# A change to a kernel

A Trainium2 kernel in raw Bass. Each change is traced through the code before it is run; then its result is given, and at the end why.

## The inputs

From the reference program:

~~~python
D_MODEL = 1024
BATCH = 1
SEQ = 512
DEPTH = 2
P_DIM = 256
D_FF = 2816
ML_HEADS = 4
ML_QK_DIM = 64
ML_V_DIM = 128
ML_CHUNK = 64
SW_Q_HEADS = 8
SW_KV_HEADS = 2
SW_HEAD_DIM = 64
WINDOW = 128
REL_BUCKETS = 32
REL_MAX_DIST = 128
EPS = 1e-6
ML_QK_W = ML_HEADS * ML_QK_DIM
ML_V_W = ML_HEADS * ML_V_DIM
SW_Q_W = SW_Q_HEADS * SW_HEAD_DIM
SW_KV_W = SW_KV_HEADS * SW_HEAD_DIM
SPLITS = (ML_QK_W, ML_QK_W, ML_V_W, ML_V_W, ML_HEADS, ML_HEADS, SW_Q_W, SW_KV_W, SW_KV_W, D_MODEL, D_MODEL)
D_IN = 2 * ML_QK_W + 2 * ML_V_W + 2 * ML_HEADS + SW_Q_W + 2 * SW_KV_W + 2 * D_MODEL
CHUNK = 128
D_MIX = D_MODEL
GMLP_HEADS = 4
GMLP_HEAD_DIM = 64
GMLP_W = GMLP_HEADS * GMLP_HEAD_DIM
SSD_HEADS = 6
SSD_HEAD_DIM = 64
SSD_W = SSD_HEADS * SSD_HEAD_DIM
SSD_GROUPS = 2
SSD_STATE = 64
SSD_CONV = 4
SSD_XBC = SSD_W + 2 * SSD_GROUPS * SSD_STATE
MLA_HEADS = 6
MLA_NOPE = 64
MLA_ROPE = 32
MLA_V = 64
MLA_W = MLA_HEADS * MLA_V
MLA_Q_RANK = 384
MLA_KV_RANK = 256
ROPE_BASE = 10000.0
def setup_inputs(seed=0):
    out = dict(first_inputs(seed))
    for name, value in second_inputs(seed + 1).items():
        if name != "x":
            out[name + "_2"] = value
    return out
def setup_inputs(seed=0):
    import zlib
    import numpy as np
    out = dict(_drawn_inputs(seed))
    spreads = {}
    factors = {'b_igate': 64.0,
     'q_norm': 6.9,
     'k_norm': 5.016,
     'sinks': 8.0,
     'ple_norm': 3.348,
     'norm_mix_g_2': 3.145,
     'gmlp_v_norm_g_2': 8.0,
     'gmlp_b_s_2': 8.0,
     'ssd_conv_b_2': 3.773,
     'ssd_norm_g_2': 18.49,
     'mla_q_norm_g_2': 8.0,
     'mla_kv_norm_g_2': 8.0,
     'norm_mlp_g_2': 2.956,
     'final_norm_g_2': 7.833,
     'ssd_d_2': 8.0}
    for name, (base, spread) in spreads.items():
        noise = np.random.default_rng([zlib.crc32(name.encode()), seed]).standard_normal(out[name].shape)
        drawn = base * np.exp(spread * noise) if base else spread * noise
        out[name] = __import__('jax').numpy.asarray(drawn.astype(out[name].dtype))
    for name, factor in factors.items():
        out[name] = (out[name] * factor).astype(out[name].dtype)
    return out
~~~

## The kernel

This version passes the check below. Parts that the changes do not touch are left out, as marked.

~~~python
from contextlib import ExitStack
import concourse.bass as bass
from concourse import mybir
F32 = mybir.dt.float32
F32R = mybir.dt.float32r
ALU = mybir.AluOpType
ACT = mybir.ActivationFunctionType
AX = mybir.AxisListType
P = 128
S = 512
D = 1024
KT = D // P
NT = S // P
# ... lines 14 to 31 left out
MLA_D = 96
# ... lines 33 to 51 left out
C_IDENT, C_ROT, C_DUP0, C_DUP1, C_MQS, C_MSQ, C_TRI, C_BACK = [P * n for n in range(8)]
C_SEL = C_ROT + MLA_D
CONSTS = 8 * P
# ... lines 55 to 65 left out
def at(layer, per_layer, const, i=None, step=0):
    e = const if layer is None else layer * per_layer + const
    return e if i is None else e + i * step
def program(nc, a):
    ctx = ExitStack()
    with ctx:
        cursor = [16512]
        def place(name, shape, dt=F32, offset=None):
            size = 4
            for n in shape[1:]:
                size *= n
            if offset is None:
                offset = cursor[0]
                cursor[0] += (size + 31) // 32 * 32
            return nc.alloc_sbuf_tensor_at(name, shape, dt, offset=offset)
        def sem(name):
            return ctx.enter_context(nc.semaphore(name))
        par2 = place("par2", [P, R2])
        p2 = place("p2", [P, 2 * R2 + KT])
        first_gains = place("first_gains", [P, 5 * KT])
        small = place("small", [P, 64])
        g_first = small[:, 48:48 + KT]
        d_skip_now = place("d_skip_now", [P, 3])
        dt_now = place("dt_now", [SSD_H, 2])
        b_gate_now = place("b_gate_now", [ML_H, 2])
        sinks_now = place("sinks_now", [P, SW_H])
        bs_now = place("bs_now", [4, P], offset=cursor[0])
        p1 = place("p1", [P, 2 * R1])
        par1 = place("par1", [P, R1])
        assert cursor[0] <= 9 * 2048, cursor[0]
        cursor[0] = 9 * 2048
        x_sb = place("x_sb", [P, KT, S])
        xh = place("xh", [P, KT, S], F32R)
        xl = place("xl", [P, KT, S], F32R)
        raw = [place(f"raw{n}", [P, SLAB]) for n in range(RAW_SLOTS)]
        wh = [place(f"wh{n}", [P, SLAB], F32R) for n in range(SPLIT_SLOTS)]
        wl = [place(f"wl{n}", [P, SLAB], F32R) for n in range(SPLIT_SLOTS)]
        tmp_all = place("tmp_all", [P, 4, S])
        tmp = [tmp_all[:, n, :] for n in range(4)]
        rstd = place("rstd", [P, S])
        acc = place("acc", [P, S])
        var = place("var", [P, S])
        const = place("const", [P, CONSTS])
        ones = place("ones", [P, P])
        union = cursor[0]
        gate_h = place("gate_h", [P, KT, 8], F32R)
        gate_l = place("gate_l", [P, KT, 8], F32R)
        gate_raw = place("gate_raw", [P, KT, 8])
        sel4 = place("sel4", [ML_H, P])
        a_col = place("a_col", [P, NT, SSD_H], offset=union + 1024)
        dt_col = place("dt_col", [P, NT, SSD_H], offset=union + 1024 + 96)
        c_col = place("c_col", [P, NT, ML_H])
        assert cursor[0] <= 63 * 2048 and union + 1280 <= cursor[0]
        cursor[0] = 63 * 2048
        bias_at = cursor[0]
        bias = place("bias", [P, SW_H, 2 * P])
        rope = place("rope", [MLA_D, 2, S], offset=bias_at)
        region = cursor[0]
        assert region % 2048 == 0
        def at_kb(name, kb, shape, dt=F32):
            return place(name, shape, dt, offset=region + int(kb * 1024))
# ... lines 127 to 135 left out
        toep = place("toep", [P, TOEP], offset=bias_at)
# ... lines 137 to 157 left out
        ml = at_kb("ml", 0, [P, KT, S], F32R)
        gate_sg = at_kb("gate_sg", 0, [P, KT, S])
        p_tok = at_kb("p_tok", 16, [P, NT, 2 * P])
        pth = at_kb("pth", 20, [P, 2, S], F32R)
        ptl = at_kb("ptl", 24, [P, 2, S], F32R)
        proj2 = at_kb("proj2", 0, [P, 18, S])
        q96 = at_kb("q96", 0, [MLA_D, MLA_H, S])
        k96 = at_kb("k96", 12, [MLA_D, MLA_H, S])
        conv = at_kb("conv", 36, [P, 5, S])
        xs_tok = at_kb("xs_tok", 46, [P, NT, 384])
        v_tok = at_kb("v_tok", 46, [P, NT, 384])
        cqh = at_kb("cqh", 52, [P, 3, S], F32R)
        cql = at_kb("cql", 58, [P, 3, S], F32R)
        ckh = at_kb("ckh", 64, [P, 2, S], F32R)
        ckl = at_kb("ckl", 68, [P, 2, S], F32R)
        gv_sq = at_kb("gv_sq", 72, [P, 2, S])
        gv_tok = at_kb("gv_tok", 76, [P, NT, 2 * P])
        ws_t = at_kb("ws_t", 80, [P, 4, P])
        ws_raw = at_kb("ws_raw", 82, [P, 4, P])
        cb = at_kb("cb", 72, [P, 1280])
        sd_w = at_kb("sd_w", 77, [P, 1280])
        sd_p = at_kb("sd_p", 82, [P, 1280])
        y_sq = at_kb("y_sq", 77, [P, 3, S])
        c_sq = at_kb("c_sq", 14, [P, 5, S])
        k_rot = at_kb("k_rot", 26, [P, S])
        rot_sin = at_kb("rot_sin", 28, [P, S])
        v_ft = at_kb("v_ft", 30, [P, 2, S])
        prob = at_kb("prob", 60, [P, 4, S])
        prob_t = [at_kb(f"prob_t{n}", kb, [P, NT, S]) for n, kb in ((0, 72), (1, 52))]
        y_sb = at_kb("y_sb", 16, [P, KT, S])
        out_tok = at_kb("out_tok", 32, [P, NT, D])
        assert region + 88 * 1024 <= nc.sbuf_usable_end, (region + 88 * 1024, nc.sbuf_usable_end)
        ident = const[:, C_IDENT:C_IDENT + P]
        dup = [const[:, c:c + P] for c in (C_DUP0, C_DUP1)]
        mask_qs = const[:, C_MQS:C_MQS + P]
        mask_sq = const[:, C_MSQ:C_MSQ + P]
        rot96 = const[0:MLA_D, C_ROT:C_ROT + MLA_D]
        tri_st = const[:, C_TRI:C_TRI + P]
        bank = [ctx.enter_context(nc.psum_tensor(f"bank{n}", [P, S], F32)) for n in range(4)]
        mb = ctx.enter_context(nc.psum_tensor("mb", [P, 4, S], F32))
        B4, B5, B6, B7 = (mb[:, n, :] for n in range(4))
        scratch = nc.dram_tensor("toeplitz_rows", [SW_H, P, TOEP], F32, kind="Internal").ap()
        names = """split_done slab_used hi_ready tile_ready tile_evacuated setup_first setup_const setup_rows setup_rel
# ... lines 201 to 212 left out
            c_squared c_ss c_inv c_rs c_bc c_scaled c_split rope_landed small_landed rot_psum rot_read rot_done
# ... lines 214 to 219 left out
        def tiles_out(B, L, t, i=None, step=0):
            return at(L, B.tiles, B.base_tile + t + 1 + TILE_BANKS, i, step)
        def tiles_in(B, L, t, i=None, step=0):
# ... lines 223 to 229 left out
        def _(sp):
            def load(B, L, n, view, src, i=None, step=0):
                need = sp.lower_val(at(L, B.slabs, B.base_slab + n + 1, i, step))
                sp.dma_start(view(raw[n % RAW_SLOTS]), src).wait_op(s.split_done, need, "sem-ge")\
# ... lines 234 to 236 left out
            def cols(w, L, c0, width, i=None, step=0):
                c = c0 if i is None else i * step + c0
                sl = slice(c0, c0 + width) if i is None else bass.ds(c, width)
                return w[bass.ds(L, 1), :, sl].rearrange("l (k p) c -> p (l k) c", p=P)
            def rows2c(w, L, r0, c0, i=None, step=0):
                sl = slice(r0, r0 + 2 * P) if i is None else bass.ds(i * step + r0, 2 * P)
                return w[bass.ds(L, 1), sl, c0:c0 + S].rearrange("l (k p) c -> p (l k) c", p=P)
            sp.dma_start(ident, a["const_pack"][:, C_IDENT:C_IDENT + P]).then_inc(s.setup_first, 16)
            for t in range(NT):
                sp.dma_start(x_tok[:, t, :], a["x"][0, t * P:(t + 1) * P, :]).then_inc(x_landed[t], 16)
            def ffn(L, wi, wo, n):
                with sp.Fori(0, FT // 2) as i:
# ... lines 249 to 252 left out
                for half in range(2):
                    n0 = n + 2 * FT + half * (FT // 2)
                    with sp.Fori(0, 2) as i:
# ... lines 256 to 259 left out
            with sp.Fori(0, 2) as L:
                ffn(L, a["ffn1_wi"], a["ffn1_wo"], S_FFN1)
                sp.wait_ge(s.toep_out, 16)
                need = sp.lower_val(tiles_out(Block1, L, T_FFN1 + 43))
                sp.dma_start(bias[:], bass.AP(scratch.tensor, P - 1, [[TOEP - 1, P], [P * TOEP, SW_H], [1, 2 * P]]))\
                  .wait_op(s.tile_evacuated, need, "sem-ge").then_inc(s.toep_in, 16)
                with nc.allow_non_contiguous_dma("eight columns and parameters of a few bytes"):
                    need = sp.lower_val(L + 1)
                    sp.dma_start(gate_raw[:], cols(a["w_in"], L, GATE_COL, 8)).wait_op(s.gate_split, need, "sem-ge")\
                      .then_inc(s.gate_landed, 16)
                    for c, name in ((0, "b_igate"), (1, "b_fgate")):
                        sp.dma_start(b_gate_now[:, c:c + 1], a[name][bass.ds(L, 1), :].rearrange("l h -> h l"))\
                          .then_inc(s.small_landed, 16)
                sp.dma_start(sinks_now[:], a["sinks"][bass.ds(L, 1), :].to_broadcast([P, SW_H])).then_inc(s.small_landed, 16)
                with sp.Fori(0, 3) as i:
# ... lines 275 to 278 left out
                with sp.Fori(0, 4) as i:
# ... lines 280 to 284 left out
                with sp.Fori(0, 2) as i:
# ... lines 286 to 288 left out
                for j in range(KT):
                    if j == 5:
                        need = sp.lower_val(tiles_out(Block1, L, T_FFN2 + 51))
                        sp.dma_start(p_tok[:], a["p"][bass.ds(L, 1), 0].rearrange("l (t p) c -> p (l t) c", p=P))\
                          .wait_op(s.tile_evacuated, need, "sem-ge").then_inc(s.p_landed, 16)
                    load(Block1, L, S_PLE + j, as3(KT, P), cols(a["w_ple_gate"], L, j * P, P))
                for d in range(2):
                    load(Block1, L, S_PLE + 8 + d, as3(2, S), cols(a["w_ple"], L, d * S, S))
            sp.wait_ge(s.lg_read, 16)
            sp.dma_start(rope[:], a["rope_pack"]).then_inc(s.rope_landed, 16)
            with sp.Fori(0, 2) as L:
                B = Block2
                w_in = a["w_in_2"]
                view = lambda c0, c1: (lambda r: r[:, 0:KT * MLA_D].rearrange("p (k c) -> p k c", k=KT)[:, :, c0:c1])
                for u, tile in enumerate(ORDER2):
                    if u == 4:
                        need = sp.lower_val(at(L, B.tiles, B.base_tile + TILE_BANKS))
                        sp.dma_start(ws_raw[:], a["gmlp_w_s_2"][bass.ds(L, 1)].rearrange("l h t s -> t (l h) s"))\
                          .wait_op(s.tile_evacuated, need, "sem-ge").then_inc(s.ws_landed, 16)
                        sp.dma_start(bs_now[:], a["gmlp_b_s_2"][bass.ds(L, 1)].rearrange("l h t -> (l h) t"))\
                          .then_inc(s.small_landed, 16)
                        with nc.allow_non_contiguous_dma("parameters of a few bytes"):
                            for c, name in ((0, "ssd_dt_bias_2"), (1, "ssd_a_log_2")):
                                sp.dma_start(dt_now[:, c:c + 1], a[name][bass.ds(L, 1), :].rearrange("l h -> h l"))\
                                  .then_inc(s.small_landed, 16)
                            for half in range(2):
                                skip = a["ssd_d_2"][bass.ds(L, 1), :].rearrange("l (i two) -> l two i", two=2)[:, half, :]
                                sp.dma_start(d_skip_now[half * 64:half * 64 + 64], skip.to_broadcast([64, 3]))\
                                  .then_inc(s.small_landed, 16)
                    if u == U_DT:
                        with nc.allow_non_contiguous_dma("six columns"):
                            load(B, L, S2_IN + u, view(0, SSD_H), cols(w_in, L, DT_COL, SSD_H))
                            sp.dma_start(view(64, MLA_D)(raw[(S2_IN + u) % RAW_SLOTS]), cols(w_in, L, KR_COL, 32))\
                              .then_inc(s.kr_landed, 16)
                    else:
                        c0 = tile * P if tile < 12 else CQ_COL + (tile - 13) * P
                        load(B, L, S2_IN + u, as3(KT, P), cols(w_in, L, c0, P))
                for u in range(3):
                    load(B, L, S2_QB + u, as3(3, 2 * MLA_D), cols(a["mla_w_qb_2"], L, u * 2 * MLA_D, 2 * MLA_D))
                for u in range(3):
                    load(B, L, S2_KVB + u, as3(2, 2 * P), cols(a["mla_w_kvb_2"], L, u * 2 * P, 2 * P))
                with sp.Fori(0, 2) as i:
                    for j in range(4):
                        load(B, L, S2_OUT + j, as3(KT, P), cols(a["w_out_2"], L, j * P, P, i, 4 * P), i, 4)
                for half in range(2):
                    n0 = S2_MLP + half * 2 * HALF2
                    with sp.Fori(0, HALF2 // 4) as i:
# ... lines 336 to 338 left out
                    for dh in range(2):
                        with sp.Fori(0, 2) as i:
# ... lines 341 to 343 left out
            for t in range(NT):
                sp.wait_ge(s.fin_copied, 2 * t + 2)
                sp.dma_start(a["out"][0, t * P:(t + 1) * P, :], out_tok[:, t, :]).then_inc(s.stored, 16)
            sp.wait_ge(s.stored, 16 * NT)
        @block.gpsimd
        def _(gp):
# ... lines 350 to 358 left out
            gp.tensor_copy(rel_wide[:], rel[:, :, None].to_broadcast([33, SW_H, TOEP_REP])).then_inc(s.consts_ready, 1)
# ... lines 360 to 366 left out
        def _(pe):
# ... lines 368 to 424 left out
            def turn(out, in_, k=P):
                if k == P:
                    return pe.transpose(out, in_, ident)
                return pe.matmul(out, in_, const[0:k, C_IDENT:C_IDENT + k], start=True, stop=True)
            x_banks = [b[:] for b in bank] + [B4, B5, B6, B7]
# ... lines 430 to 446 left out
            pe.matmul(B5[:, 0:TOEP], rel_wide[:].rearrange("k h r -> k (h r)"), onehot[:], start=True, stop=True)\
# ... lines 448 to 479 left out
            def mlstm(L):
# ... lines 481 to 483 left out
                for g, out in ((0, B4), (1, B5)):
# ... lines 485 to 489 left out
                for t in range(NT):
                    if t >= 2:
                        pe.wait_ge(s.v_copied, at(L, 5, t - 1))
                    for j in range(4):
                        last = turn(mb[:, 2 + t % 2, j * P:(j + 1) * P], proj[:, 4 + j, t * P:(t + 1) * P])
# ... lines 495 to 498 left out
                for t in range(NT):
                    last = turn(B5[:, ML_H * t:ML_H * t + ML_H], ml_rows[5][:, t * P:(t + 1) * P], ML_H)
# ... lines 501 to 503 left out
                def minus_m(h):
                    if h:
                        pe.wait_ge(s.p_ready, at(L, 16, 4 * h))
                    if h < ML_H:
                        lhs, rhs = const[0:ML_H, C_IDENT + h:C_IDENT + h + 1].to_broadcast([ML_H, P]), acc[0:ML_H, :]
# ... lines 509 to 514 left out
                for h in range(ML_H):
                    tile, half = h // 2, 64 * (h % 2)
                    def scores(j):
# ... lines 518 to 525 left out
                        pe.matmul(mb[:, 1 - j % 2, 0:S - j * P], proj[half:half + 64, 2 + tile, j * P:(j + 1) * P],
# ... lines 527 to 548 left out
                for h in range(ML_H):
                    last = pe.matmul(B5[32 * h:32 * h + 32, :], ones[:, 0:32], tmp[h][:], start=True, stop=True)
# ... lines 551 to 568 left out
            def branch(L, n, t, h, l, ds=(0, 1)):
                for d in ds:
                    unit(Block1, L, n, t + d, h, l, kts=4, c0=d * P, pitch=2 * P, new=d == 0)
            def swa(L):
                pe.wait_ge(s.qk_squared, at(L, 1, 1))
                for u in range(5):
# ... lines 575 to 577 left out
                    last = pe.matmul(out, const[:, C_SEL:C_SEL + 32], qk_sq[:, u, :], start=True, stop=True)
# ... lines 579 to 583 left out
                for h in range(ML_H):
                    pe.matmul(mb[:, h, :], const[:, C_IDENT + 32 * h:C_IDENT + 32 * h + 1].to_broadcast([P, P]), acc[:],
                              start=True, stop=True).then_inc(s.ml_bc, 1)
                pe.wait_ge(s.qk_rs, at(L, 1, 1))
                for u in range(5):
# ... lines 589 to 594 left out
                    pe.matmul(mb[:, u % 4, :], const[r:r + 32, C_BACK:C_BACK + P], src, start=True, stop=True)\
# ... lines 596 to 598 left out
                for g in range(SW_KV):
                    last = pe.matmul(mb[:, 2 + g, :], dup[g], proj[:, 16, :], start=True, stop=True)
                last.then_inc(s.kk_psum, 1)
                for t in range(NT):
                    last = turn(B5[:, t * P:(t + 1) * P], proj[:, 17, t * P:(t + 1) * P])
# ... lines 604 to 606 left out
                def logits(b):
# ... lines 608 to 611 left out
                    for i in range(SW_G):
                        h = g * SW_G + i
                        half = 64 * (h % 2)
                        out = mb[:, i % 2, (i // 2) * 2 * P + lo:(i // 2) * 2 * P + 2 * P]
# ... lines 616 to 619 left out
                for b in range(8):
# ... lines 621 to 635 left out
                    for side in sides:
                        for i in range(SW_G):
                            last = turn(mb[:, 2 + side, i * P:(i + 1) * P], lg[:, b % 2, i, side * P:(side + 1) * P])
# ... lines 639 to 658 left out
            def ple(L):
# ... lines 660 to 664 left out
                for k in range(2):
                    for t in range(NT):
                        last = turn(mb[:, k, t * P:(t + 1) * P], p_tok[:, t, k * P:(k + 1) * P])
# ... lines 668 to 686 left out
            def more_in2(L, u):
                wide = MLA_D if u == U_DT else P
                unit(Block2, L, S2_IN + u, T2_IN + u, xh, xl, width=wide, pitch=wide)
# ... lines 690 to 692 left out
            def gmlp(L):
                for u in range(4, 6):
                    more_in2(L, u)
# ... lines 696 to 699 left out
                last.then_inc(s.gv_ss, 1)
                pe.wait_ge(s.ws_landed, at(L, 16, 16))
                for h in range(4):
                    last = turn(B7[:, h * P:(h + 1) * P], ws_raw[:, h, :])
                last.then_inc(s.ws_turned, 1)
                for u in range(6, 8):
                    more_in2(L, u)
                pe.wait_ge(s.gv_normed, at(L, 1, 1))
                for t in range(NT):
                    for k in range(2):
                        o = (t % 2) * 2 * P + k * P
                        last = turn(mb[:, 1 + t // 2, o:o + P], proj2[:, 2 + k, t * P:(t + 1) * P])
                last.then_inc(s.gv_turned, 1)
                for u in range(8, 10):
                    more_in2(L, u)
                pe.wait_ge(s.gv_copied, at(L, 1, 1))
                pe.wait_ge(s.ws_copied, at(L, 1, 1))
                pe.wait_ge(s.small_landed, at(L, 5 * 16, 2 * 3 * 16 + 5 * 16))
                for k in range(2):
                    for c in range(NT):
                        for par in range(2):
                            h = 2 * k + par
                            out = mb[64 * par:64 * par + 64, k, c * P:(c + 1) * P]
                            pe.matmul(out, gv_tok[:, c, h * 64:h * 64 + 64], ws_t[:, h, :], start=True, stop=False)
                            last = pe.matmul(out, const[0:4, C_IDENT + h:C_IDENT + h + 1].to_broadcast([4, 64]),
                                             bs_now[:], start=False, stop=True)
                last.then_inc(s.gm_psum, 1)
            def ssd(L):
                more_in2(L, U_Z)
                pe.wait_ge(s.conv_silu, at(L, 1, 1))
                pe.wait_ge(s.gm_done, at(L, 1, 1))
                for t in range(NT):
                    for k in range(3):
                        last = turn(mb[:, t, k * P:(k + 1) * P], conv[:, k, t * P:(t + 1) * P])
                last.then_inc(s.xs_turned, 1)
                more_in2(L, U_Z + 1)
                pe.wait_ge(s.dt_rows_done, at(L, 1, 1))
                pe.wait_ge(s.xs_copied, at(L, 1, 1))
                for t in range(NT):
                    turn(B5[:, t * SSD_H:(t + 1) * SSD_H], acc[0:SSD_H, t * P:(t + 1) * P], SSD_H)
                    last = turn(B5[:, 64 + t * SSD_H:64 + (t + 1) * SSD_H], var[0:SSD_H, t * P:(t + 1) * P], SSD_H)
                last.then_inc(s.dcol_turned, 1)
                def products(g):
                    for j in range(NT):
                        c = 4 * g + j
# ... lines 745 to 750 left out
                        pe.matmul(mb[:, 1 + j % 2, 0:S - j * P], conv[64 * g:64 * g + 64, 3, j * P:(j + 1) * P],
                                  conv[64 * g:64 * g + 64, 4, j * P:S], start=True, stop=True).then_inc(s.cb_ready, 1)
                def decays(h):
                    if h:
                        pe.wait_ge(s.abc_copied, at(L, SSD_H, h))
                    pe.matmul(B4, const[0:SSD_H, C_IDENT + h:C_IDENT + h + 1].to_broadcast([SSD_H, P]), acc[0:SSD_H, :],
                              start=True, stop=True).then_inc(s.abc_ready, 1)
                decays(0)
                more_in2(L, U_Z + 2)
                more_in2(L, U_C)
                for h in range(SSD_H):
# ... lines 762 to 766 left out
                    if h < 4:
                        more_in2(L, U_C + 1 + h)
                    else:
                        if h == 4:
                            pe.wait_ge(s.c_squared, at(L, 1, 1))
                            pe.wait_ge(s.cb_copied, at(L, 8, 8))
                            for k in range(3):
                                pe.matmul(B5[0:64, :], ones[:, 0:64], c_sq[:, k, :], start=k == 0, stop=k == 2)
                            for k in range(2):
                                last = pe.matmul(B5[64:P, :], ones[:, 0:64], c_sq[:, 3 + k, :], start=k == 0, stop=k == 1)
# ... lines 777 to 780 left out
                    if h == SSD_H - 1:
                        pe.wait_ge(s.c_rs, at(L, 1, 1))
                        pe.wait_ge(s.abc_copied, at(L, SSD_H, SSD_H))
                        for g in range(2):
                            last = pe.matmul(mb[:, g, :], const[:, C_IDENT + 64 * g:C_IDENT + 64 * g + 1].to_broadcast([P, P]),
                                             tmp[2][:], start=True, stop=True)
                        last.then_inc(s.c_bc, 1)
                    out = mb[half:half + 64, 2 + tile % 2, :]
# ... lines 789 to 796 left out
            def mla(L):
# ... lines 798 to 802 left out
                pe.matmul(B5[0:MLA_D, :], rot96, proj2[0:MLA_D, 12, :], start=True, stop=True).then_inc(s.rot_psum, 1)
# ... lines 804 to 814 left out
                for g in range(2):
                    last = pe.matmul(mb[:, 2 + g, :], const[:, C_IDENT + 64 * g:C_IDENT + 64 * g + 1].to_broadcast([P, P]),
                                     tmp[0][:], start=True, stop=True)
                last.then_inc(s.y_bc, 1)
                for h in range(MLA_H):
# ... lines 820 to 824 left out
                    pe.wait_ge(s.rot_read, at(L, 1 + MLA_H, max(1, h)))
                    pe.matmul(mb[0:MLA_D, 2 + (h + 1) % 2, :], rot96, q96[:, h, :], start=True, stop=True)\
# ... lines 827 to 830 left out
                    for t in range(NT):
                        last = pe.matmul(mb[:, h % 2, t * 64:(t + 1) * 64], v_ft[64:P, h % 2, t * P:(t + 1) * P],
                                         const[64:P, C_IDENT + 64:C_IDENT + P], start=True, stop=True)
# ... lines 834 to 845 left out
                def turned(c):
# ... lines 847 to 850 left out
                    for j in range(n + 1):
                        last = turn(mb[:, c % 2, j * P:(j + 1) * P], prob[:, c % 4, j * P:(j + 1) * P])
                    last.then_inc(s.at_ready, 1)
                def head_out(h):
# ... lines 855 to 858 left out
                    for j in range(NT):
                        last = pe.matmul(mb[half:half + 64, 2 + h % 2, j * P:S], v_tok[:, j, h * 64:h * 64 + 64],
# ... lines 861 to 911 left out
            for c in range(2 * NT):
# ... lines 913 to 915 left out
                for j in range(4):
                    last = turn(mb[:, c % 4, j * P:(j + 1) * P], y_sb[:, 4 * side + j, t * P:(t + 1) * P])
                last.then_inc(s.fin_turned, 1)
        @block.scalar
        def _(act):
# ... lines 921 to 1065 left out
            act.dma_start(const[:, P:CONSTS], a["const_pack"][:, P:CONSTS]).then_inc(s.setup_const, 16)
# ... lines 1067 to 1069 left out
            x_banks = [b[:] for b in bank] + [B4, B5, B6, B7]
# ... lines 1071 to 1083 left out
            act.dma_start(scratch.rearrange("h (r e) c -> (h r) e c", e=SW_H), toep[:, None, :].to_broadcast([P, SW_H, TOEP]))\
# ... lines 1085 to 1108 left out
            def ssd(L):
# ... lines 1110 to 1148 left out
                act.activation(var[:], B5, ACT.Copy).then_inc(s.c_scaled, 1)
            def mla(L):
# ... lines 1151 to 1154 left out
                act.activation(k96[64:MLA_D, :, :], k_rot[64:MLA_D, None, :].to_broadcast([32, MLA_H, S]), ACT.Copy)\
# ... lines 1156 to 1161 left out
                for h in range(MLA_H):
                    act.wait_ge(s.vt_psum, at(L, MLA_H, h + 1))
                    act.activation(v_tok[:, :, h * 64:h * 64 + 64], mb[:, h % 2, 0:NT * 64].rearrange("p (t c) -> p t c", t=NT),
# ... lines 1165 to 1167 left out
                def copied(c):
# ... lines 1169 to 1172 left out
                    act.activation(prob_t[h % 2][:, 0:n + 1, n * P:(n + 1) * P],
                                   mb[:, c % 2, 0:(n + 1) * P].rearrange("p (j q) -> p j q", j=n + 1), ACT.Copy)\
# ... lines 1175 to 1205 left out
        def _(dve):
# ... lines 1207 to 1214 left out
            def read_tile(B, L, t, out, scale, i=None, step=0, rows=(0, P), inc=1):
                dve.wait_ge(s.tile_ready, tiles_in(B, L, t, i, step))
                r0, r1 = rows
# ... lines 1218 to 1250 left out
            def scaled_tile(B, L, k, t, out, i=None, step=0, rows=(0, P), inc=1):
                dve.wait_ge(s.rstd_ready, norm_no(B, L, k))
                return read_tile(B, L, t, out, rstd, i, step, rows, inc)
# ... lines 1254 to 1266 left out
            dve.tensor_copy(toep[:], B5[:, 0:TOEP]).then_inc(s.toep_row, 1)
# ... lines 1268 to 1291 left out
            def mlstm(L):
# ... lines 1293 to 1295 left out
                dve.tensor_tensor(fp[:], B5[0:ML_H, :], rstd[0:ML_H, :], ALU.mult)
# ... lines 1297 to 1299 left out
                for t in range(NT):
                    dve.wait_ge(s.v_turned, at(L, 5, t + 1))
                    dve.tensor_copy(mv_tok[:, t, :], mb[:, 2 + t % 2, :]).then_inc(s.v_copied, 1)
# ... lines 1303 to 1307 left out
                dve.tensor_tensor_scan(fc[:], ones[0:ML_H, 0:1].to_broadcast([ML_H, S]), lf[:], 0.0, ALU.mult, ALU.add)
# ... lines 1309 to 1318 left out
                dve.tensor_copy(c_col[:].rearrange("p t h -> p (t h)"), B5[:, 0:NT * ML_H]).then_inc(s.c_copied, 1)
                more_in(L, 15)
                def minus_m(h):
                    dve.wait_ge(s.bc_ready, at(L, ML_H + 1, h + 1))
                    dve.tensor_copy(neg_m[:], B4)
                    dve.tensor_tensor(neg_md[:].rearrange("p (t q) -> p t q", t=NT), B4.rearrange("p (t q) -> p t q", t=NT),
                                      mask_sq[:, None, :].to_broadcast([P, NT, P]), ALU.add).then_inc(s.bc_copied, 1)
# ... lines 1326 to 1329 left out
                for h in range(ML_H):
                    for j in range(NT):
# ... lines 1332 to 1337 left out
                        dve.scalar_tensor_tensor(out=ml_p[:, o:o + w], in0=mb[:, 1 - j % 2, 0:w], scalar=0.125,
# ... lines 1339 to 1355 left out
                dve.scalar_tensor_tensor(out=acc[:], in0=B5, scalar=1.0 / P, in1=acc[:], op0=ALU.mult, op1=ALU.add)
# ... lines 1357 to 1365 left out
            def swa(L):
# ... lines 1367 to 1375 left out
                for h in range(ML_H):
                    dve.wait_ge(s.ml_bc, at(L, ML_H, h + 1))
                    dve.tensor_tensor(num_sb[:, h, :], num_sb[:, h, :], mb[:, h, :], ALU.mult).then_inc(s.ml_bc_read, 1)
                for u in range(5):
                    gain = small[:, 0:1] if u < 4 else par1[:, R_KN:R_KN + 1]
                    dve.wait_ge(s.qk_bc, at(L, 5, u + 1))
                    dve.scalar_tensor_tensor(out=proj[:, 12 + u, :], in0=proj[:, 12 + u, :], scalar=gain,
                                             in1=mb[:, u % 4, :], op0=ALU.mult, op1=ALU.mult).then_inc(s.qk_bc_read, 1)
# ... lines 1384 to 1386 left out
                for g in range(SW_KV):
                    last = dve.tensor_copy(kk[:, g, :], mb[:, 2 + g, :])
                last.then_inc(s.kk_copied, 1)
                dve.wait_ge(s.v_turned, at(L, 5, 5))
                dve.tensor_copy(sv_tok[:].rearrange("p t c -> p (t c)"), B5).then_inc(s.v_copied, 1)
                def of_side(buf, side):
                    return buf.rearrange("p (i two) k -> p two i k", two=2)[:, side]
                def biased(b):
# ... lines 1395 to 1398 left out
                    for side in range(2):
                        last = dve.tensor_tensor(of_side(lg[:, b % 2], side)[:, :, lo:2 * P],
                                                 mb[:, side, :].rearrange("p (i k) -> p i k", i=2)[:, :, lo:2 * P],
# ... lines 1402 to 1415 left out
                for b in range(8):
# ... lines 1417 to 1430 left out
                    for side in ((0, 1) if n else (1,)):
                        last = dve.tensor_copy(pt_sb[:, side].rearrange("p i q -> p (i q)"), mb[:, 2 + side, :])
# ... lines 1433 to 1457 left out
            def ple(L):
# ... lines 1459 to 1462 left out
                for k in range(2):
                    last = split(pth[:, k, :], ptl[:, k, :], mb[:, k, :])
# ... lines 1465 to 1467 left out
                for j in range(KT):
# ... lines 1469 to 1472 left out
                    if j == 3:
                        dve.tensor_copy(g_first, first_gains[:, bass.ds(L * KT + KT, KT)])
                        first_half(Block1, L, Block1.norms, g_first)
            with dve.Fori(0, 2) as L:
                dve.tensor_copy(par1[:], p1[:, bass.ds(L * R1, R1)])
                dve.drain()
                ffn(L, 0, g_first, par1[:, R_MIX:R_MIX + KT], T_FFN1, 0)
                norm(Block1, L, 1, par1[:, R_MIX:R_MIX + KT])
                dve.wait_ge(s.small_landed, at(L, 3 * 16, 3 * 16))
                dve.wait_ge(s.gate_landed, at(L, 16, 16))
                split(gate_h[:], gate_l[:], gate_raw[:]).then_inc(s.gate_split, 1)
                for u in range(12):
                    more_in(L, u)
                mlstm(L)
                dve.wait_ge(s.toep_in, at(L, 16, 16))
                swa(L)
                gated(L)
                ffn(L, 2, par1[:, R_FFN2:R_FFN2 + KT], par1[:, R_PLE:R_PLE + KT], T_FFN2, FT)
                ple(L)
            def more_in2(L, u):
                tile = ORDER2[u]
                rows = (0, MLA_D) if u == U_DT else (0, P)
                scaled_tile(Block2, L, 0, T2_IN + u, proj2[rows[0]:rows[1], tile, :], rows=rows)
            def convolve(L, k):
                more_in2(L, 4 + k)
                w = lambda tap: par2[:, Q_CW + 5 * tap + k:Q_CW + 5 * tap + k + 1]
                dve.drain()
                dve.tensor_scalar(conv[:, k, :], proj2[:, 7 + k, :], w(3), par2[:, Q_CB + k:Q_CB + k + 1], ALU.mult,
                                  ALU.add)
                for tap in range(3):
                    lag = 3 - tap
                    dve.drain()
                    last = dve.scalar_tensor_tensor(out=conv[:, k, lag:S], in0=proj2[:, 7 + k, 0:S - lag], scalar=w(tap),
                                                    in1=conv[:, k, lag:S], op0=ALU.mult, op1=ALU.add)
                return last
            def gmlp(L):
                for u in range(4):
                    more_in2(L, u)
                for k in range(2):
                    convolve(L, k)
                dve.wait_ge(s.gv_ss, at(L, 1, 1))
                invert(tmp[0][:], B4, 1.0 / (2 * P)).then_inc(s.gv_inv, 1)
                dve.wait_ge(s.ws_turned, at(L, 1, 1))
                dve.tensor_tensor(ws_t[:], B7.rearrange("p (h t) -> p h t", h=4),
                                  tri_st[:, None, :].to_broadcast([P, 4, P]), ALU.mult).then_inc(s.ws_copied, 1)
                convolve(L, 2)
                dve.wait_ge(s.gv_rs, at(L, 1, 1))
                for k in range(2):
                    last = dve.scalar_tensor_tensor(out=proj2[:, 2 + k, :], in0=proj2[:, 2 + k, :],
                                                    scalar=par2[:, Q_GV + k:Q_GV + k + 1], in1=tmp[1][:], op0=ALU.mult,
                                                    op1=ALU.mult)
                last.then_inc(s.gv_normed, 1)
                convolve(L, 3)
                dve.wait_ge(s.gv_turned, at(L, 1, 1))
                for q in range(2):
                    last = dve.tensor_copy(gv_tok[:, 2 * q:2 * q + 2, :].rearrange("p t c -> p (t c)"), mb[:, 1 + q, :])
                last.then_inc(s.gv_copied, 1)
                convolve(L, 4).then_inc(s.conv_done, 1)
                more_in2(L, U_DT)
                dve.drain()
                dve.wait_ge(s.small_landed, at(L, 5 * 16, 2 * 3 * 16 + 5 * 16))
                dve.tensor_scalar(tmp[2][0:SSD_H, :], proj2[0:SSD_H, 12, :], dt_now[:, 0:1], None, ALU.add)\
                   .then_inc(s.dt_pre, 1)
                dve.wait_ge(s.gm_psum, at(L, 1, 1))
                for k in range(2):
                    last = dve.tensor_tensor(proj2[:, k, :], mb[:, k, :], proj2[:, k, :], ALU.mult)
                last.then_inc(s.gm_done, 1)
            def ssd(L):
                pre, e1 = tmp[2][0:SSD_H, :], tmp[3][0:SSD_H, :]
                more_in2(L, U_Z)
                dve.wait_ge(s.xs_turned, at(L, 1, 1))
                for t in range(NT):
                    last = dve.tensor_copy(xs_tok[:, t, :], mb[:, t, 0:384])
                last.then_inc(s.xs_copied, 1)
                dve.wait_ge(s.dt_log, at(L, 1, 1))
# ... lines 1548 to 1552 left out
                dve.tensor_tensor_scan(acc[0:SSD_H, :], ones[0:SSD_H, 0:1].to_broadcast([SSD_H, S]), tmp[0][0:SSD_H, :], 0.0,
                                       ALU.mult, ALU.add).then_inc(s.dt_rows_done, 1)
                more_in2(L, U_Z + 1)
                dve.wait_ge(s.dcol_turned, at(L, 1, 1))
                dve.tensor_scalar(a_col[:].rearrange("p t h -> p (t h)"), B5[:, 0:NT * SSD_H], -1.0, None, ALU.mult)
                dve.tensor_copy(dt_col[:].rearrange("p t h -> p (t h)"), B5[:, 64:64 + NT * SSD_H]).then_inc(s.dcol_copied, 1)
                dve.drain()
                def products(g):
                    for j in range(NT):
                        o, w = ML_OFF[j], S - j * P
                        dve.wait_ge(s.cb_ready, at(L, 8, 4 * g + j + 1))
                        dve.tensor_copy(cb[:, o:o + w], mb[:, 1 + j % 2, 0:w]).then_inc(s.cb_copied, 1)
                def decays(h):
                    dve.wait_ge(s.abc_ready, at(L, SSD_H, h + 1))
                    dve.tensor_copy(tmp[0][:], B4)
                    dve.tensor_tensor(tmp[1][:].rearrange("p (t q) -> p t q", t=NT), B4.rearrange("p (t q) -> p t q", t=NT),
                                      mask_sq[:, None, :].to_broadcast([P, NT, P]), ALU.add).then_inc(s.abc_copied, 1)
                def latent(k):
                    more_in2(L, U_C + k)
# ... lines 1572 to 1579 left out
                more_in2(L, U_Z + 2)
                latent(0)
                for h in range(SSD_H):
# ... lines 1583 to 1599 left out
                    elif h == 4:
                        dve.wait_ge(s.c_ss, at(L, 1, 1))
                        dve.tensor_scalar(tmp[2][0:64, :], B5[0:64, :], 1.0 / 384, EPS, ALU.mult, ALU.add)
                        dve.tensor_scalar(tmp[2][64:P, :], B5[64:P, :], 1.0 / 256, EPS, ALU.mult, ALU.add)
                        dve.drain()
                        dve.reciprocal(tmp[2][:], tmp[2][:]).then_inc(s.c_inv, 1)
                        for k in range(2):
                            split(xh[:, k, :], xl[:, k, :], proj2[:, k, :])
                        dve.drain()
                    if h % 2:
                        dve.wait_ge(s.y_psum, at(L, SSD_H, h + 1))
                        if h == 1:
                            dve.wait_ge(s.z_silu, at(L, 1, 1))
                        dve.scalar_tensor_tensor(out=conv[:, tile, :], in0=conv[:, tile, :], scalar=d_skip_now[:, tile:tile + 1],
                                                 in1=mb[:, 2 + tile % 2, :], op0=ALU.mult, op1=ALU.add)
                        dve.drain()
                        dve.tensor_tensor(conv[:, tile, :], proj2[:, 4 + tile, :], conv[:, tile, :], ALU.mult)\
                           .then_inc(s.y_done, 1)
            def mla(L):
                B = Block2
                dve.wait_ge(s.c_scaled, at(L, 1, 1))
                for h in range(4):
                    read_tile(B, L, T2_QB + h, q96[:, h, :], acc, rows=(0, MLA_D))
                rows = slice(64, MLA_D)
                dve.wait_ge(s.rot_psum, at(L, 1 + MLA_H, 1))
                dve.tensor_tensor(rot_sin[rows, :], B5[rows, :], rope[rows, 1, :], ALU.mult).then_inc(s.rot_read, 1)
                dve.tensor_tensor(k_rot[rows, :], proj2[rows, 12, :], rope[rows, 0, :], ALU.mult)
                dve.drain()
                dve.tensor_tensor(k_rot[rows, :], k_rot[rows, :], rot_sin[rows, :], ALU.add).then_inc(s.rot_done, 1)
                dve.wait_ge(s.y_ss, at(L, 1, 1))
                dve.tensor_scalar(tmp[0][:], B7, 1.0 / 192, EPS, ALU.mult, ALU.add)
                dve.drain()
                dve.reciprocal(tmp[0][:], tmp[0][:]).then_inc(s.y_inv, 1)
                for h in range(4, MLA_H):
                    read_tile(B, L, T2_QB + h, q96[:, h, :], acc, rows=(0, MLA_D))
                dve.wait_ge(s.y_bc, at(L, 1, 1))
                for k, scale in ((0, B6), (2, B7), (1, tmp[0][:])):
                    last = dve.scalar_tensor_tensor(out=tmp[1 + k][:], in0=conv[:, k, :], in1=scale, op0=ALU.mult,
                                                    scalar=par2[:, Q_SSD + k:Q_SSD + k + 1], op1=ALU.mult)
                    if k == 2:
                        last.then_inc(s.y_bc_read, 1)
                dve.drain().then_inc(s.y_scaled, 1)
                for h in range(MLA_H):
                    t = T2_KVB + h
                    src = bank[(B.base_tile + t) % TILE_BANKS]
# ... lines 1645 to 1670 left out
                def head_split(h):
                    half = 64 * (h % 2)
                    dve.wait_ge(s.ao_ready, at(L, MLA_H, h + 1))
                    split(xh[half:half + 64, 5 + h // 2, :], xl[half:half + 64, 5 + h // 2, :],
                          mb[half:half + 64, 2 + h % 2, :]).then_inc(s.ao_done, 1)
# ... lines 1676 to 1685 left out
            def rotate(L, h):
                dve.wait_ge(s.rot_psum, at(L, 1 + MLA_H, h + 2))
                dve.tensor_tensor(rot_sin[0:MLA_D, :], mb[0:MLA_D, 2 + (h + 1) % 2, :], rope[:, 1, :], ALU.mult)\
                   .then_inc(s.rot_read, 1)
                dve.tensor_tensor(q96[:, h, :], q96[:, h, :], rope[:, 0, :], ALU.mult)
                dve.drain()
                dve.tensor_tensor(q96[:, h, :], q96[:, h, :], rot_sin[0:MLA_D, :], ALU.add).then_inc(s.rot_done, 1)
                dve.drain()
            with dve.Fori(0, 2) as L:
                B = Block2
                dve.tensor_copy(par2[:], p2[:, bass.ds(L * R2, R2)])
# ... lines 1697 to 1705 left out
                for half in range(2):
# ... lines 1707 to 1716 left out
                    for j in range(KT):
                        add_x(B, L, t0 + HALF2 + j, j, inc=3 if half and j == KT - 1 else 1)
                        if half and j == 3:
                            dve.tensor_copy(g_first, first_gains[:, bass.ds(L * KT + 3 * KT, KT)])
                            first_half(B, L, B.norms, g_first)
            norm(Last, None, 0, None)
            dve.wait_ge(s.rstd_ready, 13)
            for j in range(KT):
                last = dve.scalar_tensor_tensor(out=y_sb[:, j, :], in0=x_sb[:, j, :], scalar=p2[:, 2 * R2 + j:2 * R2 + j + 1],
                                                in1=rstd[:], op0=ALU.mult, op1=ALU.mult)
            last.then_inc(s.fin_y, 1)
            for c in range(2 * NT):
                t, side = c // 2, c % 2
                dve.wait_ge(s.fin_turned, c + 1)
                dve.tensor_copy(out_tok[:, t, side * S:(side + 1) * S], mb[:, c % 4, :]).then_inc(s.fin_copied, 1)
ML_OFF = [0, 512, 896, 1152]
X_ORDER = (0, 1, 4, 2, 5, 3, 6, 7)
N_ROWS = 10 + 1 + 4 + 2
def constants(np):
    pack = np.zeros((P, CONSTS), np.float32)
    r = np.arange(P)
    pack[:, C_IDENT:C_IDENT + P] = np.eye(P)
    for half in range(2):
        pack[64 * half:64 * half + 64, C_SEL + 16 * half:C_SEL + 16 * half + 16] = 1.0
        pack[16 * half::32, C_BACK + 64 * half:C_BACK + 64 * half + 64] = 1.0
    sel4 = (np.arange(ML_H)[:, None] == r[None, :] // 32).astype(np.float32)
    pack[:, C_DUP0:C_DUP0 + P] = r[:, None] == r[None, :] % 64
    pack[:, C_DUP1:C_DUP1 + P] = r[:, None] == 64 + r[None, :] % 64
    pack[:, C_MQS:C_MQS + P] = np.where(r[None, :] <= r[:, None], 0.0, NEG)
    pack[:, C_MSQ:C_MSQ + P] = np.where(r[None, :] >= r[:, None], 0.0, NEG)
    for i in range(16):
        pack[80 + i, C_ROT + 64 + i] = -1.0
        pack[64 + i, C_ROT + 80 + i] = 1.0
    pack[:, C_TRI:C_TRI + P] = r[None, :] >= r[:, None]
    dist = 255 - np.arange(TOEP)
    far = 16 + (np.log(np.maximum(dist, 1) / 16) / np.log(128 / 16) * 16).astype(np.int32)
    bucket = np.where(dist < 16, dist, np.minimum(far, 31))
    inside = (dist >= 0) & (dist < P)
    onehot = ((np.arange(32)[:, None] == bucket[None, :]) & inside[None, :]).astype(np.float32)
    onehot = np.concatenate([onehot, np.where(inside, 0.0, NEG).astype(np.float32)[None, :]])
    rope = np.zeros((MLA_D, 2, S), np.float32)
    rope[:, 0] = 1.0
    inv_freq = np.power(np.float32(10000.0), -np.arange(16, dtype=np.float32) / np.float32(16))
    ang = np.arange(S, dtype=np.float32)[:, None] * inv_freq[None, :]
    for part in (64, 80):
        rope[part:part + 16, 0] = np.cos(ang).T
        rope[part:part + 16, 1] = np.sin(ang).T
    return {"const_pack": pack, "sel4": sel4, "onehot": onehot, "rope_pack": rope}
_INS = ['x', 'p', 'ffn1_norm', 'ffn1_wi', 'ffn1_wo', 'mix_norm', 'w_in', 'b_igate', 'b_fgate', 'ml_out_norm', 'q_norm',
        'k_norm', 'sinks', 'rel_bias', 'w_a', 'w_b', 'w_out', 'ffn2_norm', 'ffn2_wi', 'ffn2_wo', 'ple_norm', 'w_ple_gate',
        'w_ple', 'norm_mix_g_2', 'w_in_2', 'gmlp_v_norm_g_2', 'gmlp_w_s_2', 'gmlp_b_s_2', 'ssd_conv_w_2', 'ssd_conv_b_2',
# ... lines 1768 to 1784 left out
~~~

## The check

Each version is built for the chip and then run in the instruction-level simulator with its race detector on. The run must end, and the outputs must be finite and agree with the reference within bounds. A version can fail by a data race, a semaphore race, a deadlock, NaN or inf, wrong values, a read of memory that it has not written, or a refusal by the build. The simulator fills memory that was never written with NaN and refuses most reads of bytes that still belong to an earlier tile.

## Change 1, to the kernel above

~~~diff
--- before.py
+++ after.py
@@ -1622,7 +1622,7 @@
                     read_tile(B, L, T2_QB + h, q96[:, h, :], acc, rows=(0, MLA_D))
                 rows = slice(64, MLA_D)
                 dve.wait_ge(s.rot_psum, at(L, 1 + MLA_H, 1))
-                dve.tensor_tensor(rot_sin[rows, :], B5[rows, :], rope[rows, 1, :], ALU.mult).then_inc(s.rot_read, 1)
+                dve.tensor_tensor(rot_sin[0:32, :], B5[rows, :], rope[rows, 1, :], ALU.mult).then_inc(s.rot_read, 1)
                 dve.tensor_tensor(k_rot[rows, :], proj2[rows, 12, :], rope[rows, 0, :], ALU.mult)
                 dve.drain()
                 dve.tensor_tensor(k_rot[rows, :], k_rot[rows, :], rot_sin[rows, :], ALU.add).then_inc(s.rot_done, 1)
~~~

### Trace

1. The diff has one hunk, in the vector engine's `mla(L)`. The product `B5[rows, :] * rope[rows, 1, :]`, with `rows = slice(64, MLA_D)`, so partitions 64 to 95, is now written to `rot_sin[0:32, :]` instead of `rot_sin[rows, :]`. The shape stays [32, 512]. Touched: `rot_sin` (region + 28 KiB, 2 KiB per partition), PSUM bank B5, `rope`, and semaphore `rot_read`, whose increment stays on the same instruction.

2. Is the new operand legal? Inputs start at partition 64 in both PSUM (B5) and SBUF (`rope`); the output starts at partition 0, and all are 32 partitions long. Start partitions 0 and 64 are quadrant starts. The Trainium skill's Vector engine page restricts two SBUF inputs starting in different quadrants; here only one input is in SBUF and the other is in PSUM, so that rule is not met. An output in another quadrant than the inputs only makes an instruction held. The kernel has such a shift elsewhere in the other direction of memory: `dve.tensor_tensor(fp[:], B5[0:ML_H, :], rstd[0:ML_H, :], ...)` stays at 0, so it gives no evidence either way. The printed rules give no refusal for this operand.

3. Who reads `rot_sin` next? `dve.tensor_tensor(k_rot[rows, :], k_rot[rows, :], rot_sin[rows, :], ALU.add).then_inc(s.rot_done, 1)` still reads partitions 64 to 95. Its two SBUF inputs both start at partition 64, so it is legal. Question: who wrote `rot_sin[64:96]` before it in layer L = 0? The former writer was the changed line. The other writer by name is `rotate(L, h)`, which writes `rot_sin[0:MLA_D, :]`; it waits for `rot_psum` at h + 2, so it comes after the first rotation, whose value is 1. In layer 0 no write under the name precedes the read.

4. Do other names cover the bytes region + 28 to 30 KiB on partitions 64 to 95? `place` with an offset creates overlapping tensors. `proj2` at 0 is [128, 18, 512] fp32, 36 KiB, so it covers 0 to 36 KiB; 28 KiB is its tile index 14. `c_sq` at 14 KiB is 5 tiles, 10 KiB, to 24 KiB. `k96` at 12 KiB is `MLA_H` = 6 tiles, to 24 KiB. `k_rot` is 26 to 28 KiB, tile 13. `v_ft` starts at 30 KiB. So `proj2` tiles 13 to 17 hold the latent columns: `c0 = ... CQ_COL + (tile - 13) * P` for tiles 13 upward, and `latent(k)` calls `more_in2(L, U_C + k)`, which writes `proj2[0:128, tile, :]` through `scaled_tile`. Tile 14 is one of the five latent tiles. Bytes at 28 KiB are therefore written on all partitions, finite, before `mla`.

5. Does the simulator then refuse the read as belonging to another tile? These are raw addresses from `alloc_sbuf_tensor_at`, aliased by the author throughout, such as `ml` and `gate_sg`, both at 0. No pool frees a tile here. Written bits follow bytes, so the bytes of tile 14 count as written. A NaN from unwritten memory is closed by the write of `proj2[:, 14, :]` in step 4.

6. What value results? In layer 0, `k_rot[64:96]` becomes k·cos plus raw latent tile 14 rows 64 to 95, instead of k·cos plus rotated k·sin. In layer 1, latent writes refill tile 14 before `mla` again, so the same wrong addend appears. The act engine then broadcasts it: `act.activation(k96[64:MLA_D, :, :], k_rot[64:MLA_D, None, :]...`. All six heads' rotary keys are wrong.

7. Is the addend small enough to hide? The latent is a normalized input times weights, the same projection that gives `k_rot`'s own input, so it is of the same order as the rotary key. It alters 32 of 96 logit dimensions in every head. With `mla_q_norm_g_2` and `mla_kv_norm_g_2` scaled by 8, the queries are large, so the softmax responds strongly to keys. The output goes through `xh[..., 5 + h // 2, :]` into the out projection and then the residual.

8. Is there a new race? The write at partitions 0 to 31 of tile 14 could meet a reader of the latent `proj2` tile 14. The squares and split of the latent are read earlier; `dve.wait_ge(s.c_scaled, ...)` stands at the head of `mla`, and in the passing code partitions 64 to 95 of those bytes were overwritten at this same point. Whole-tile accesses on 128 partitions order both ranges alike. The later `rotate` write of partitions 0 to 95 is on the same engine, after a `dve.drain()`. The read of partitions 64 to 95 against the latent writes is also on the vector engine, drained between.

9. Semaphore counts are unchanged: `rot_read` and `rot_done` increment once each, so no wait starves.

10. The forecast is finite but wrong keys on every schedule. A stale-read refusal is second, closed by the aliased `proj2` write in step 4.

Verdict before the run: it gives wrong values (chance of passing: 3 in 100).

### Result

The version read memory that it had not written, or went out of bounds.

~~~text
RuntimeError: Attempt to read data for sbuf tensor rot_sin_162 (id: 119) accessed memory that's potentially conflicting with
  - proj2_142 (line 80, 
~~~

## Trying a fix

The message, cut after "(line 80,", reports a read of `rot_sin_162` on bytes that conflict with `proj2_142`. The changed product fills `rot_sin[0:32, :]`, but the add behind the drain reads `rot_sin[rows, :]`, partitions 64 to 95. In layer 0 no `rot_sin` write has reached them: `rotate` waits for the second rotation. Both tensors cover region + 28 to 30 KiB; tile 14 of `proj2` holds 28 + 2 KiB, so those partitions still belong to `proj2`. The add has to read partitions 0 to 31. Moving only that operand would pair it with `k_rot[rows, :]` in another quadrant, which the Trainium skill's Vector engine page says the compiler back end refuses. The cosine product therefore has to move too, while the sum stays where the scalar engine reads it. `rotate` writes and reads the same rows.

~~~diff
--- before.py
+++ after.py
@@ -1624,7 +1624,7 @@
                 dve.wait_ge(s.rot_psum, at(L, 1 + MLA_H, 1))
                 dve.tensor_tensor(rot_sin[0:32, :], B5[rows, :], rope[rows, 1, :], ALU.mult).then_inc(s.rot_read, 1)
-                dve.tensor_tensor(k_rot[rows, :], proj2[rows, 12, :], rope[rows, 0, :], ALU.mult)
-                dve.drain()
-                dve.tensor_tensor(k_rot[rows, :], k_rot[rows, :], rot_sin[rows, :], ALU.add).then_inc(s.rot_done, 1)
+                dve.tensor_tensor(k_rot[0:32, :], proj2[rows, 12, :], rope[rows, 0, :], ALU.mult)
+                dve.drain()
+                dve.tensor_tensor(k_rot[rows, :], k_rot[0:32, :], rot_sin[0:32, :], ALU.add).then_inc(s.rot_done, 1)
                 dve.wait_ge(s.y_ss, at(L, 1, 1))
                 dve.tensor_scalar(tmp[0][:], B7, 1.0 / 192, EPS, ALU.mult, ALU.add)
~~~

Both products now land on partitions 0 to 31, the drain stands before the add, and the add reads only those rows. Each instruction's SBUF inputs share a start quadrant, and the sum reaches `k_rot[64:96]` as before. Counts and space are unchanged. The new write covers rows 0 to 31 of `proj2` tile 13; a left-out reader of those rows alone could race, but the latent accesses are likely whole tiles finished before `c_scaled`. That risk is small. Chance of passing: 92 in 100.

The patched version passed the check.

The run confirms that the read is accepted and the outputs agree; the patched version was not run on a chip. The patch cures the fault and keeps the moved product. It adds no wait; it gives up only the cosine product's old place on partitions 64 to 95. The two edits were tested together, not singly. That readers of `proj2` tile 13 likely finish before `c_scaled` was a guess at left-out lines. No other printed place needs mending.

## Why change 1 failed

The deciding rule comes from the stated check: most reads of bytes that still belong to an earlier tile are refused, this one too, although the bytes are written and finite. Before the change, the product took partitions 64 to 95 under the name `rot_sin` just ahead of the add, which protected the read.

By the code a chip would be harmed as well: the add would take latent values in place of the rotated sine term, giving wrong rotary keys (not run).

The trace in hindsight. Step 5 went wrong. It closed with "Written bits follow bytes, so the bytes of tile 14 count as written" and assumed that only pool tiles have owners. The refusal is a test apart from the NaN fill, and the run shows that it also holds for tensors placed by `alloc_sbuf_tensor_at`. Steps 3 and 4 already held the answer; step 10 ranked the refusal second on the strength of step 5.

Steps 6 and 7 describe what would follow if the read were let through, which suits a chip, not this run.

Step 2 calls the `fp[:]` line a shift in "the other direction", yet its inputs start at partition 0, so it shows no shift, as the step itself then grants. Its claim that an output in another quadrant than the inputs makes an instruction held is also wrong: the Trainium skill's page "VectorE: DVE Perf Modes" compares the output's start quadrant with that of the last output into the same memory.

Step 8's "Whole-tile accesses on 128 partitions order both ranges alike" holds only if every reader of tile 14 takes all 128 partitions, and some lines of those readers are left out.

To carry over. When a change moves a write to other partitions of a tensor that shares its bytes with another, check who last wrote the partitions still read, and under which name: in most reads finite bytes from the other tensor are refused here, not read as wrong values.
